# First-trip peeling of the output-projection loops, and a primed credit count for the down-projection PSUM banks

A Trainium2 kernel in raw Bass, reviewed for correctness before it was run.

## The reference

~~~python
import jax, jax.numpy as jnp
from jax import lax
import numpy as np
D_MODEL = 1024
BATCH = 1
SEQ = 2048
DEPTH = 1
DEC_BATCH = 1
DEC_SEQ = 64
PAST_LEN = 512
CHUNK = 64
QBLOCK = 128
HEAD_DIM = 64
N_HEADS = (D_MODEL // 2) // HEAD_DIM
N_KV_HEADS = 2
IDX_HEADS = 8
IDX_DIM = 32
TOPK_MAX = 256
MEM_TOKENS = 256
MEM_HEADS = 4
MEM_WIDTH = MEM_HEADS * HEAD_DIM
POOL_WIDTH = D_MODEL // 4
POOL_GROUPS = 4
POOL_WINDOWS = (2, 4, 8, 16)
POOL_HIST = 15
ATTN_WIDTH = N_HEADS * HEAD_DIM
MIX_WIDTH = POOL_WIDTH + ATTN_WIDTH + MEM_WIDTH
D_FF = 2816
CONV_W = 3
ROPE_THETA = 500000.0
ROT_DIM = HEAD_DIM // 4
IDX_ROT_DIM = IDX_DIM // 4
EPS = 1e-6
SPLITS = (POOL_WIDTH, N_HEADS * HEAD_DIM, N_KV_HEADS * HEAD_DIM, N_KV_HEADS * HEAD_DIM,
          IDX_HEADS * IDX_DIM, IDX_DIM, IDX_HEADS, MEM_WIDTH)
IN_WIDTH = sum(SPLITS)
kernel_name = "hybrid_pool_dsa_memory_streaming_step"
def rms_norm(x, g):
    xf = x.astype(jnp.float32)
    y = xf * lax.rsqrt(jnp.mean(xf * xf, axis=-1, keepdims=True) + EPS)
    return (y * g.astype(jnp.float32)).astype(x.dtype)
def partial_rope(x, pos, rot_dim):
    half = rot_dim // 2
    inv = ROPE_THETA ** (-jnp.arange(half, dtype=jnp.float32) / half)
    ang = pos.astype(jnp.float32)[:, None] * inv[None, :]
    cos = jnp.cos(ang)[:, None, :]
    sin = jnp.sin(ang)[:, None, :]
    xr = x[..., :rot_dim].astype(jnp.float32)
    x1, x2 = xr[..., :half], xr[..., half:]
    rot = jnp.concatenate([x1 * cos - x2 * sin, x2 * cos + x1 * sin], axis=-1)
    return jnp.concatenate([rot.astype(x.dtype), x[..., rot_dim:]], axis=-1)
def project(x, pos, lw):
    B, T, _ = x.shape
    n = rms_norm(x, lw['norm1'])
    proj = n @ lw['w_in']
    cuts = [int(c) for c in np.cumsum(SPLITS)[:-1]]
    u, q, k, v, qi, ki, wi, qm = jnp.split(proj, cuts, axis=-1)
    q = partial_rope(rms_norm(q.reshape(B, T, N_HEADS, HEAD_DIM), lw['q_norm']), pos, ROT_DIM)
    k = partial_rope(rms_norm(k.reshape(B, T, N_KV_HEADS, HEAD_DIM), lw['k_norm']), pos, ROT_DIM)
    v = v.reshape(B, T, N_KV_HEADS, HEAD_DIM)
    qi = partial_rope(qi.reshape(B, T, IDX_HEADS, IDX_DIM), pos, IDX_ROT_DIM) * (IDX_DIM ** -0.5)
    ki = partial_rope(ki.reshape(B, T, 1, IDX_DIM), pos, IDX_ROT_DIM)[:, :, 0]
    wi = wi * (IDX_HEADS ** -0.5)
    qm = rms_norm(qm.reshape(B, T, MEM_HEADS, HEAD_DIM), lw['mem_q_norm'])
    return u, q, k, v, qi, ki, wi, qm
def pool_mixer(u, hist, pos0, lw):
    B, T, W = u.shape
    ext = jnp.concatenate([hist, u], axis=1)
    extf = ext.astype(jnp.float32)
    cs = jnp.concatenate([jnp.zeros((B, 1, W), jnp.float32), jnp.cumsum(extf, axis=1)], axis=1)
    pos = pos0 + jnp.arange(T)
    gw = W // POOL_GROUPS
    means = []
    for g, w in enumerate(POOL_WINDOWS):
        c0, c1 = g * gw, (g + 1) * gw
        s = cs[:, POOL_HIST + 1:POOL_HIST + 1 + T, c0:c1] - cs[:, POOL_HIST + 1 - w:POOL_HIST + 1 - w + T, c0:c1]
        cnt = jnp.minimum(w, pos + 1).astype(jnp.float32)[None, :, None]
        means.append(s / cnt)
    z = (jnp.concatenate(means, axis=-1) - u.astype(jnp.float32)).reshape(B, T, POOL_GROUPS, gw)
    y = jnp.einsum('btgc,gcd->btgd', z, lw['pool_w'].astype(jnp.float32)).reshape(B, T, W)
    y = y * lw['pool_scale'].astype(jnp.float32)
    return y.astype(u.dtype), ext[:, -POOL_HIST:]
def dsa_block(q, qi, wi, limit, k, v, ki, top_k):
    B, T = q.shape[0], q.shape[1]
    L = k.shape[1]
    s = jnp.einsum('bthd,bsd->bths', qi.astype(jnp.float32), ki.astype(jnp.float32))
    score = jnp.einsum('bth,bths->bts', wi.astype(jnp.float32), jax.nn.relu(s))
    visible = jnp.arange(L)[None, :] < limit[:, None]
    score = jnp.where(visible[None], score, -jnp.inf)
    top_val, top_idx = lax.top_k(score, top_k)
    valid = jnp.isfinite(top_val)
    take = jax.vmap(lambda rows, idx: rows[idx])
    k_sel = take(k, top_idx).astype(jnp.float32)
    v_sel = take(v, top_idx).astype(jnp.float32)
    qg = q.reshape(B, T, N_KV_HEADS, N_HEADS // N_KV_HEADS, HEAD_DIM).astype(jnp.float32)
    logits = jnp.einsum('btjgd,btnjd->btjgn', qg, k_sel) * (HEAD_DIM ** -0.5)
    logits = jnp.where(valid[:, :, None, None, :], logits, -jnp.inf)
    p = jax.nn.softmax(logits, axis=-1)
    o = jnp.einsum('btjgn,btnjd->btjgd', p, v_sel)
    return o.reshape(B, T, N_HEADS * HEAD_DIM).astype(q.dtype)
def dsa_prompt(q, qi, wi, k, v, ki, top_k):
    B, S = q.shape[0], q.shape[1]
    nb = S // QBLOCK
    def blocks(a):
        return jnp.swapaxes(a.reshape((B, nb, QBLOCK) + a.shape[2:]), 0, 1)
    limit = ((jnp.arange(S) // CHUNK + 1) * CHUNK).reshape(nb, QBLOCK)
    out = lax.map(lambda a: dsa_block(a[0], a[1], a[2], a[3], k, v, ki, top_k),
                  (blocks(q), blocks(qi), blocks(wi), limit))
    return jnp.swapaxes(out, 0, 1).reshape(B, S, N_HEADS * HEAD_DIM)
def memory_kv(mem, lw):
    B, M, _ = mem.shape
    m = rms_norm(mem, lw['mem_norm'])
    mk = rms_norm((m @ lw['w_mem_k']).reshape(B, M, MEM_HEADS, HEAD_DIM), lw['mem_k_norm'])
    mv = (m @ lw['w_mem_v']).reshape(B, M, MEM_HEADS, HEAD_DIM)
    return mk, mv
def mem_attend(qm, mk, mv):
    B, T = qm.shape[0], qm.shape[1]
    logits = jnp.einsum('bthd,bmhd->bhtm', qm.astype(jnp.float32), mk.astype(jnp.float32)) * (HEAD_DIM ** -0.5)
    p = jax.nn.softmax(logits, axis=-1)
    o = jnp.einsum('bhtm,bmhd->bthd', p, mv.astype(jnp.float32))
    return o.reshape(B, T, MEM_WIDTH).astype(qm.dtype)
def out_and_ffn(x, a_pool, a_attn, a_mem, conv_hist, lw):
    h = x + jnp.concatenate([a_pool, a_attn, a_mem], axis=-1) @ lw['w_out']
    n = rms_norm(h, lw['norm2'])
    up = n @ lw['w_up']
    T = up.shape[1]
    ext = jnp.concatenate([conv_hist, up], axis=1)
    c = lw['conv_b']
    for j in range(CONV_W):
        c = c + ext[:, j:j + T] * lw['conv_w'][j]
    g, val = jnp.split(c, 2, axis=-1)
    y = h + (jax.nn.silu(g) * val) @ lw['w_down']
    return y, ext[:, -(CONV_W - 1):]
def prompt_layer(x, mem, lw):
    B, S, _ = x.shape
    pos = jnp.arange(S)
    u, q, k, v, qi, ki, wi, qm = project(x, pos, lw)
    a_pool, pool_state = pool_mixer(u, jnp.zeros((B, POOL_HIST, POOL_WIDTH), x.dtype), 0, lw)
    a_attn = dsa_prompt(q, qi, wi, k, v, ki, min(TOPK_MAX, S // 4))
    mk, mv = memory_kv(mem, lw)
    a_mem = mem_attend(qm, mk, mv)
    y, conv_state = out_and_ffn(x, a_pool, a_attn, a_mem,
                                jnp.zeros((B, CONV_W - 1, 2 * D_FF), x.dtype), lw)
    return y, (k, v, ki, mk, mv, pool_state, conv_state)
def sample_layer(x, ck, cv, cki, cmk, cmv, cpool, cconv, lw):
    B, T, _ = x.shape
    P = ck.shape[1]
    pos = P + jnp.arange(T)
    u, q, k, v, qi, ki, wi, qm = project(x, pos, lw)
    a_pool, pool_state = pool_mixer(u, cpool, P, lw)
    L = P + T
    k_all = jnp.concatenate([ck, k], axis=1)
    v_all = jnp.concatenate([cv, v], axis=1)
    ki_all = jnp.concatenate([cki, ki], axis=1)
    a_attn = dsa_block(q, qi, wi, jnp.full((T,), L, jnp.int32), k_all, v_all, ki_all, min(TOPK_MAX, L // 4))
    a_mem = mem_attend(qm, cmk, cmv)
    y, conv_state = out_and_ffn(x, a_pool, a_attn, a_mem, cconv, lw)
    return y, (k, v, ki, pool_state, conv_state)
def setup_inputs(seed: int = 0) -> dict:
    key = jax.random.key(seed)
    ks = jax.random.split(key, 32)
    f32 = jnp.float32
    def nrm(k, shape, scale=1.0):
        return jax.random.normal(k, shape, f32) * scale
    def gain(k, shape):
        return 1.0 + 0.02 * jax.random.normal(k, shape, f32)
    gw = POOL_WIDTH // POOL_GROUPS
    return {
        "x_prompt": nrm(ks[0], (BATCH, SEQ, D_MODEL)),
        "x_sample": nrm(ks[1], (DEC_BATCH, DEC_SEQ, D_MODEL)),
        "mem_prompt": nrm(ks[2], (BATCH, MEM_TOKENS, D_MODEL)),
        "cache_k": nrm(ks[3], (DEPTH, DEC_BATCH, PAST_LEN, N_KV_HEADS, HEAD_DIM)),
        "cache_v": nrm(ks[4], (DEPTH, DEC_BATCH, PAST_LEN, N_KV_HEADS, HEAD_DIM)),
        "cache_kidx": nrm(ks[5], (DEPTH, DEC_BATCH, PAST_LEN, IDX_DIM)),
        "cache_mem_k": nrm(ks[6], (DEPTH, DEC_BATCH, MEM_TOKENS, MEM_HEADS, HEAD_DIM)),
        "cache_mem_v": nrm(ks[7], (DEPTH, DEC_BATCH, MEM_TOKENS, MEM_HEADS, HEAD_DIM)),
        "state_pool": nrm(ks[8], (DEPTH, DEC_BATCH, POOL_HIST, POOL_WIDTH)),
        "state_ffn_conv": nrm(ks[9], (DEPTH, DEC_BATCH, CONV_W - 1, 2 * D_FF)),
        "norm1": gain(ks[10], (DEPTH, D_MODEL)),
        "w_in": nrm(ks[11], (DEPTH, D_MODEL, IN_WIDTH), D_MODEL ** -0.5),
        "q_norm": gain(ks[12], (DEPTH, HEAD_DIM)),
        "k_norm": gain(ks[13], (DEPTH, HEAD_DIM)),
        "pool_w": nrm(ks[14], (DEPTH, POOL_GROUPS, gw, gw), gw ** -0.5),
        "pool_scale": 1.0 + 0.1 * jax.random.normal(ks[15], (DEPTH, POOL_WIDTH), f32),
        "mem_norm": gain(ks[16], (DEPTH, D_MODEL)),
        "w_mem_k": nrm(ks[17], (DEPTH, D_MODEL, MEM_WIDTH), D_MODEL ** -0.5),
        "w_mem_v": nrm(ks[18], (DEPTH, D_MODEL, MEM_WIDTH), D_MODEL ** -0.5),
        "mem_q_norm": gain(ks[19], (DEPTH, HEAD_DIM)),
        "mem_k_norm": gain(ks[20], (DEPTH, HEAD_DIM)),
        "w_out": nrm(ks[21], (DEPTH, MIX_WIDTH, D_MODEL), MIX_WIDTH ** -0.5),
        "norm2": gain(ks[22], (DEPTH, D_MODEL)),
        "w_up": nrm(ks[23], (DEPTH, D_MODEL, 2 * D_FF), D_MODEL ** -0.5),
        "conv_w": nrm(ks[24], (DEPTH, CONV_W, 2 * D_FF), CONV_W ** -0.5),
        "conv_b": nrm(ks[25], (DEPTH, 2 * D_FF), 0.01),
        "w_down": nrm(ks[26], (DEPTH, D_FF, D_MODEL), D_FF ** -0.5),
    }
def reference(x_prompt, x_sample, mem_prompt, cache_k, cache_v, cache_kidx, cache_mem_k, cache_mem_v,
              state_pool, state_ffn_conv, norm1, w_in, q_norm, k_norm, pool_w, pool_scale, mem_norm,
              w_mem_k, w_mem_v, mem_q_norm, mem_k_norm, w_out, norm2, w_up, conv_w, conv_b, w_down):
    xp = x_prompt
    xs = x_sample
    p_states = []
    s_states = []
    for l in range(DEPTH):
        lw = {'norm1': norm1[l], 'w_in': w_in[l], 'q_norm': q_norm[l], 'k_norm': k_norm[l],
              'pool_w': pool_w[l], 'pool_scale': pool_scale[l], 'mem_norm': mem_norm[l],
              'w_mem_k': w_mem_k[l], 'w_mem_v': w_mem_v[l], 'mem_q_norm': mem_q_norm[l],
              'mem_k_norm': mem_k_norm[l], 'w_out': w_out[l], 'norm2': norm2[l], 'w_up': w_up[l],
              'conv_w': conv_w[l], 'conv_b': conv_b[l], 'w_down': w_down[l]}
        xp, st_p = prompt_layer(xp, mem_prompt, lw)
        p_states.append(st_p)
        xs, st_s = sample_layer(xs, cache_k[l], cache_v[l], cache_kidx[l], cache_mem_k[l], cache_mem_v[l],
                                state_pool[l], state_ffn_conv[l], lw)
        s_states.append(st_s)
    k_p, v_p, kidx_p, memk_p, memv_p, pool_p, conv_p = [jnp.stack(z) for z in zip(*p_states)]
    k_s, v_s, kidx_s, pool_s, conv_s = [jnp.stack(z) for z in zip(*s_states)]
    return (xp, xs, k_p, v_p, kidx_p, memk_p, memv_p, pool_p, conv_p, k_s, v_s, kidx_s, pool_s, conv_s)
_drawn_inputs = setup_inputs
def setup_inputs(seed=0):
    import zlib
    import numpy as np
    out = dict(_drawn_inputs(seed))
    spreads = {}
    factors = {'norm1': 2.824,
     'q_norm': 8.0,
     'k_norm': 2.813,
     'mem_norm': 2.847,
     'mem_q_norm': 8.0,
     'mem_k_norm': 2.954,
     'norm2': 2.816,
     'conv_b': 8.0,
     'state_pool': 2.867}
    for name, (base, spread) in spreads.items():
        noise = np.random.default_rng([zlib.crc32(name.encode()), seed]).standard_normal(out[name].shape)
        drawn = base * np.exp(spread * noise) if base else spread * noise
        out[name] = __import__('jax').numpy.asarray(drawn.astype(out[name].dtype))
    for name, factor in factors.items():
        out[name] = (out[name] * factor).astype(out[name].dtype)
    return out
~~~

## The kernel before

This version passed the check below.

Parts that the change does not touch are left out, as marked.

~~~python
import numpy as np
from contextlib import ExitStack
import concourse.bass as bass
import concourse.mybir as mybir
from concourse.alu_op_type import AluOpType as ALU
F32, F32R, I32 = mybir.dt.float32, mybir.dt.float32r, mybir.dt.int32
ACT = mybir.ActivationFunctionType
AX = mybir.AxisListType
P = 128
D, SEQ, TS, PAST = 1024, 2048, 64, 512
ROWS = SEQ + TS
KC = D // P
NB = SEQ // P
HD, NH, NKV = 64, 8, 2
GQ = NH // NKV
IH, ID = 8, 32
MT, MH = 256, 4
PW, PG, HIST = 256, 4, 15
WINDOWS = (2, 4, 8, 16)
FF = 2816
FT = FF // P
CHUNK = 64
EPS = 1e-6
U0, Q0, K0, V0, QI0, KI0, WI0, QM0, INW = 0, 256, 768, 896, 1024, 1280, 1312, 1320, 1576
GROUPS = ((0, 512), (512, 1024), (1024, 1320), (1320, 1576))
LS = PAST + TS
TOPK_P, TOPK_S = min(256, SEQ // 4), min(256, LS // 4)
SLOT_Q, SLOT_QI, SLOT_QM, SLOT_K, SLOT_KI = 0, 8, 16, 20, 22
NSLOT = 23
MASKED = -1.0e30
UNSEEN, TAKEN, TAKEN_BELOW = -2.0e38, -3.0e38, -2.5e38
class Steps:
    def __init__(self, eng, sem, done=0):
        self.eng, self.sem, self.done = eng, sem, done
    def step(self, instruction):
        instruction.then_inc(self.sem, 1)
        self.done = self.done + 1
        self.eng.wait_ge(self.sem, self.done)
RSQRT_SEED = 1597463007.0
def rsqrt(dve, st, r, v, t, signal=None):
    st.step(dve.tensor_scalar(r.bitcast(I32), v.bitcast(I32), -0.5, RSQRT_SEED, ALU.mult, ALU.add))
    for i in range(4):
# ... lines 43 to 53 left out
class Pool_:
    def __init__(self, nc, ctx, tag):
        self.nc, self.ctx, self.tag = nc, ctx, tag
    def sb(self, name, shape, dt=F32):
        return self.ctx.enter_context(self.nc.sbuf_tensor(f"{self.tag}_{name}", shape, dt))
    def ps(self, name, shape, dt=F32):
        return self.ctx.enter_context(self.nc.psum_tensor(f"{self.tag}_{name}", shape, dt))
    def sem(self, name):
        return self.ctx.enter_context(self.nc.semaphore(f"{self.tag}_{name}"))
# ... lines 63 to 69 left out
def phase_memory(nc, t, keep):
    with ExitStack() as ctx:
# ... lines 72 to 92 left out
        LOADS = 11
# ... lines 94 to 126 left out
        def _(act):
# ... lines 128 to 133 left out
            for i in range(2):
                act.wait_ge(xt, i + 1)
                if i:
                    act.wait_ge(product, i)
                for h in range(2):
                    ins = act.activation(xhi[:, 4 * h:4 * h + 4, :], ps_x[:, 512 * h:512 * h + 512].rearrange("p (c n) -> p c n", n=P), ACT.Copy)
                ins.then_inc(x_hi, 1)
        @block.tensor
        def _(pe):
            pe.wait_ge(ident_ready, 1)
            pe.wait_ge(loaded, 16 * LOADS)
            for i in range(2):
# ... lines 146 to 150 left out
                pe.wait_ge(x_lo, i + 1)
                pe.wait_ge(w_lo, KC)
                for c in range(KC):
                    for n, (a, b) in enumerate(((xhi, whi), (xhi, wlo), (xlo, whi))):
                        ins = pe.matmul(ps_kv[:, i, :], a[:, c, :], b[:, c, :], start=(c == 0 and n == 0), stop=(c == KC - 1 and n == 2))
                ins.then_inc(product, 1)
            for g in range(7):
                pe.wait_ge(stacked, (1, 2, 3, 4, 5, 5, 6)[g])
                if g >= 2:
                    pe.wait_ge(kept, g - 1)
                for s in range(4):
                    ins = pe.transpose(ps_t[:, g % 2, P * s:P * s + P], stack[:, 4 * g + s, :].bitcast(F32), ident[:, :])
                ins.then_inc(turned, 1)
        @block.vector
        def _(dve):
# ... lines 166 to 169 left out
            for c in range(KC):
                dve.wait_ge(w_hi, c + 1)
                dve.scalar_tensor_tensor(wlo[:, c, :], wraw[:, c, :], gain[:, c:c + 1], whi[:, c, :].bitcast(F32),
                                         ALU.mult, ALU.subtract).then_inc(w_lo, 1)
            for i in range(2):
                dve.wait_ge(x_hi, i + 1)
# ... lines 176 to 179 left out
            for i in range(2):
                dve.wait_ge(product, i + 1)
                st.step(dve.tensor_scalar(kv[:, i, :], ps_kv[:, i, :], rs[:, i:i + 1], None, ALU.mult))
                keys = kv[:, i, 0:256].rearrange("p (h d) -> p h d", d=HD)
# ... lines 184 to 196 left out
            for g in range(7):
# ... lines 198 to 205 left out
                else:
                    ins = dve.tensor_copy(keep["kisT"][:, 0:512], ps_t[:, g % 2, :])
                ins.then_inc(kept, 1)
            dve.wait_ge(kept, 7)
def split_rows(dve, st, out, x, n, signal=None):
    st.step(dve.tensor_copy(out[:, :, 0:n], x))
    last = dve.tensor_tensor(out[:, :, n:2 * n], x, out[:, :, 0:n].bitcast(F32), ALU.subtract)
    if signal is not None:
        last.then_inc(signal, 1)
def split_index(dve, st, out, x, key, signal=None):
    hi, lo = ((0, 2), (1, 3)) if key else ((0, 1), (2, 3))
    part = lambda n: out[:, :, ID * n:ID * n + ID]
# ... lines 218 to 224 left out
def phase_project(nc, t, keep):
    with ExitStack() as ctx:
# ... lines 227 to 257 left out
        NCONST = 12
        STORES = 3
        N_T = 8
        def pipeline(main=None, prepare=None, turn=None, finish=None, loop=None, steps=None):
            stages = [s or (lambda *_: None) for s in (main, prepare, turn, finish)]
            def call(stage, n, u, i):
# ... lines 264 to 299 left out
        def _(sp):
# ... lines 301 to 315 left out
            for c in range(KC):
                if c >= 2:
                    sp.wait_ge(w_lo, c - 1)
                sp.dma_start(wraw[:, c % 2, :], t["w_in"].rearrange("l (c p) n -> c p (l n)", p=P)[c]).then_inc(w_loaded[c % 2], 16)
            def rows_of(name, n, T, width):
# ... lines 321 to 344 left out
        def _(pool):
            pool.memset(pool_w[:, :, :], 0.0).then_inc(cleared, 1)
            pool.memset(u_old_s[:, :], 0.0).then_inc(cleared, 1)
            def load(n, u, T, i, first=False):
                if not first:
                    pool.wait_ge(xt, n - 1)
# ... lines 351 to 366 left out
        def _(act):
# ... lines 368 to 379 left out
            def scale(n, u, T, i):
# ... lines 381 to 385 left out
                for g, (a, b) in enumerate(GROUPS):
                    act.wait_ge(product, 4 * n + g + 1)
                    act.activation(pr[0:T, u, a:b], ps_g[0:T, g, 0:b - a], ACT.Identity, scale=rs[0:T, u:u + 1]).then_inc(product_read, 1)
            def place(n, u, T, i):
# ... lines 390 to 398 left out
        def _(pe):
# ... lines 400 to 406 left out
            def product_of(n, u, T, i):
                pe.wait_ge(x_lo, n + 1)
                if isinstance(n, int) and n == 0:
                    pe.wait_ge(w_lo, KC)
                for g, (a, b) in enumerate(GROUPS):
                    if not (isinstance(n, int) and n == 0):
                        pe.wait_ge(product_read, 4 * (n - 1) + g + 1)
                    for c in range(KC):
                        for k, (p, q) in enumerate(((xhi, whi), (xhi, wlo), (xlo, whi))):
                            ins = pe.matmul(ps_g[0:T, g, 0:b - a], p[:, c, 0:T], q[:, c, a:b], start=(c == 0 and k == 0), stop=(c == KC - 1 and k == 2))
                    ins.then_inc(product, 1)
            def turn_stack(n, u, T, i):
                pe.wait_ge(prepared, n + 1)
# ... lines 420 to 443 left out
        def _(dve):
# ... lines 445 to 452 left out
            for c in range(KC):
                dve.wait_ge(w_hi, c + 1)
                dve.scalar_tensor_tensor(wlo[:, c, :], wraw[:, c % 2, :], gain[:, c:c + 1], whi[:, c, :].bitcast(F32),
                                         ALU.mult, ALU.subtract).then_inc(w_lo, 1)
            def turn(n, u, T, i):
                dve.wait_ge(squares, n + 1)
# ... lines 459 to 473 left out
            def prepare(n, u, T, i):
# ... lines 475 to 495 left out
                w_at = keep["w8"][0:T, bass.ds(n, 1), :].rearrange("p n h -> p (n h)")
                dve.tensor_scalar(w_at, row[:, WI0:QM0], (IH * ID) ** -0.5, None, ALU.mult).then_inc(heads_ready, 1)
                split_rows(dve, st, stack[0:T, SLOT_Q:SLOT_Q + 8, :], heads[:, 0:8, :], HD)
                split_rows(dve, st, stack[0:T, SLOT_K:SLOT_K + 2, :], heads[:, 8:10, :], HD)
# ... lines 500 to 531 left out
BLOCKS = [Rows(n) for n in range(NB + 1)]
def phase_attend(nc, t, keep):
    with ExitStack() as ctx:
# ... lines 535 to 559 left out
        KEY_LOADS, Q_LOADS = 7, 5
        NHEADS = NH + 1
# ... lines 562 to 569 left out
        def logit_count(b, h, s):
            return NH * segs_before[b.n] + b.n + h * len(b.segs) + s
        def copy_groups(eng, e, b, h):
            count = len(b.groups) if h < NH else 2
            for g in range(count):
                index = group_index(b, h, g)
                if index % 2 != e:
                    continue
                eng.wait_ge(turned, index + 1)
                if h == 9:
                    tiles, dst = (4, 2)[g], rowsT[:, 4 * g:4 * g + (4, 2)[g], 0:b.T]
                    if b.n:
                        eng.wait_ge(stored, 16 * b.n)
                    pieces = [(P, dst, ps_p[:, e, 0:P * tiles])]
                else:
                    seq = NHEADS * b.n + h
                    if seq >= 2:
                        eng.wait_ge(pv_done, seq - 1 if h else seq)
                    tiles = b.groups[g] if h < NH else [(0, P)] * 4
                    full = sum(hi - lo == P for lo, hi in tiles)
# ... lines 590 to 599 left out
        def _(sp):
# ... lines 601 to 608 left out
            sp.dma_start(keep["vs"][0:TS, 4, :], t["new_v_sample"].rearrange("l b s h d -> (l b s) (h d)")).then_inc(keys_loaded, 16)
            def load(b):
                u = b.n % 2
                if b.n >= 2:
# ... lines 613 to 615 left out
                for lo, hi in ((0, HD), (HD, P)):
                    for a, slot, count in ((0, SLOT_Q, 8), (8, SLOT_QM, 4)):
                        sp.dma_start(qb[lo:hi, u, a:a + count, 0:b.T].bitcast(F32), src[P - hi:P - lo, slot:slot + count, 0:b.T]).then_inc(q_loaded[u], 16)
            load(BLOCKS[0])
            load(BLOCKS[1])
            for b in BLOCKS:
                for g in range(2):
                    e, count = bank_reads(group_index(b, 9, g))
                    sp.wait_ge(copied[e], count)
                sp.dma_start(t["mixT"][PW:D, b.at:b.at + b.T].rearrange("(c p) n -> p c n", p=P), rowsT[:, :, 0:b.T]).then_inc(stored, 16)
                if b.n + 2 <= NB:
# ... lines 627 to 637 left out
        def _(pe):
# ... lines 639 to 684 left out
            def turn_group(index, pieces, T):
                e, count = bank_reads(index)
                if count > 1:
                    pe.wait_ge(copied[e], count - 1)
                for i, (src, width) in enumerate(pieces):
                    ins = pe.transpose(ps_p[0:width, e, P * i:P * i + T], src, ident[0:T, 0:T])
                ins.then_inc(turned, 1)
            def head_values(b, h):
# ... lines 693 to 702 left out
                def multiply(g):
                    e, count = bank_reads(group_index(b, h, g))
                    pe.wait_ge(copied[e], count)
                    if g == 0 and h % GQ == 0:
                        pe.wait_ge(rows_ready, 3 * b.n + h // GQ)
# ... lines 708 to 774 left out
        def _(dve):
            st = Steps(dve, dve_steps)
            def pick(b, part):
                T, S = b.T, b.S
# ... lines 779 to 805 left out
            def mask_logits(b, h):
                u, T = b.n % 2, b.T
                first = logit_count(b, h, 0)
                if h == NH:
# ... lines 810 to 813 left out
                    dve.wait_ge(masked, first + 1)
                    dve.tensor_scalar(neg[0:T, u, 8:12], neg[0:T, u, 8:12], -1.0, None, ALU.mult).then_inc(neg_ready, 1)
                    return
                if h >= 2 or b.n:
# ... lines 818 to 824 left out
                for s, (lo, hi) in enumerate(b.segs):
                    dve.wait_ge(logits, first + s + 1)
                    dve.tensor_tensor_reduce(probs[0:T, h % 2, lo:hi], ps_l[0:T, (first + s) % 2, 0:hi - lo], mask[0:T, u, lo:hi],
                                             1.0, -3.0e38, ALU.add, ALU.max, peaks[0:T, h % 2, s:s + 1]).then_inc(masked, 1)
                dve.wait_ge(masked, first + len(b.segs))
                st.step(dve.tensor_reduce(neg[0:T, u, h:h + 1], peaks[0:T, h % 2, 0:len(b.segs)], AX.X, ALU.max))
                dve.tensor_scalar(neg[0:T, u, h:h + 1], neg[0:T, u, h:h + 1], -1.0, None, ALU.mult).then_inc(neg_ready, 1)
            def divide(b, q):
                u, T = b.n % 2, b.T
# ... lines 834 to 849 left out
            for b in BLOCKS:
                mask_logits(b, 0)
                for h in range(NHEADS):
                    if h + 1 < NHEADS:
                        mask_logits(b, h + 1)
                    if h < 8 and not b.sample:
                        pick(BLOCKS[b.n + 1], h)
                    copy_groups(dve, 1, b, h)
                    if h in (3, 7, 8):
                        divide(b, h // GQ)
                copy_groups(dve, 1, b, 9)
HALF = ROWS // 2
NS, SUB = 3, HALF // 3
PROMPT_1 = SEQ - HALF
EDGES = [(a, min(a + P, HALF)) for a in range(0, HALF, P)]
def row_tiles(ch, starts):
    tiles = []
    cuts = sorted(set(starts) | ({PROMPT_1} if ch else set()) | {HALF})
    for lo, hi in zip(cuts[:-1], cuts[1:]):
        for a in range(lo, hi, P):
            w = min(P, hi - a)
            sample = ch == 1 and a >= PROMPT_1
            tiles.append((a, w, "sample" if sample else "prompt", a - PROMPT_1 if sample else HALF * ch + a))
    return tiles
def phase_mix(nc, t, ch, ident, ones, hT, nhi, nlo):
    with ExitStack() as ctx:
        m = Pool_(nc, ctx, f"mix{ch}")
        wraw = m.sb("wraw", [P, 2, KC, P])
        whi, wlo = m.sb("whi", [P, 2, KC, P], F32R), m.sb("wlo", [P, 2, KC, P], F32R)
        tiles = row_tiles(ch, [SUB * s for s in range(NS)])
        xs = m.sb("xs", [P, 2, len(tiles), P])
        sq, acc = m.sb("sq", [P, 2, HALF]), m.sb("acc", [P, HALF])
        gain = m.sb("gain", [P, KC])
        ss, rs, tmp = m.sb("ss", [P, len(EDGES)]), m.sb("rs", [P, len(EDGES)]), m.sb("tmp", [P, len(EDGES)])
        diag = m.sb("diag", [P, len(EDGES), P])
        ps_h, ps_n = m.ps("ps_h", [P, 2, NS, 512]), m.ps("ps_n", [P, 512])
        pair = lambda name: [m.sem(f"{name}{u}") for u in range(2)]
        mixed, mix_hi, mix_lo, gain_loaded = m.sem("mixed"), m.sem("mix_hi"), m.sem("mix_lo"), m.sem("gain_loaded")
        w_loaded, x_loaded, w_lo, product, kept, added = (pair(n) for n in ("w_loaded", "x_loaded", "w_lo", "product", "kept", "added"))
        summed, scaled, spread, normed, n_hi = (m.sem(n) for n in ("summed", "scaled", "spread", "normed", "n_hi"))
        pool_steps, dve_steps = m.sem("pool"), m.sem("dve")
        block = ctx.enter_context(nc.Block())
        @block.sync
        def _(sp):
            for k in range(KC):
                sp.dma_start(nlo[:, k, :].bitcast(F32), t["mixT"][P * k:P * k + P, HALF * ch:HALF * ch + HALF]).then_inc(mixed, 16)
            sp.dma_start(gain[:, :], t["norm2"].rearrange("l (c p) -> p (l c)", p=P), allow_slow_non_contiguous=True).then_inc(gain_loaded, 16)
            with sp.Fori(0, KC // 2) as i:
                for u in range(2):
                    cols = bass.ds((2 * i + u) * P, P)
                    sp.wait_ge(w_lo[u], i)
                    sp.dma_start(wraw[:, u, :, :], t["w_out"].rearrange("l (c p) n -> p (l c) n", p=P)[:, :, cols]).then_inc(w_loaded[u], 16)
                    sp.wait_ge(product[u], i)
                    for r, (_, w, kind, row) in enumerate(tiles):
                        sp.dma_start(xs[0:w, u, r, :], t[f"x_{kind}"][0, row:row + w, cols]).then_inc(x_loaded[u], 16)
        @block.gpsimd
        def _(pool):
            with pool.Fori(0, KC // 2) as i:
                for u in range(2):
                    pool.wait_ge(w_loaded[u], 16 * (i + 1))
                    pool.wait_ge(product[u], i)
                    one = ones[:, 0:1].unsqueeze(1).broadcast_to([P, KC, P])
                    pool.tensor_tensor(whi[:, u, :, :], wraw[:, u, :, :], one, ALU.mult).then_inc(pool_steps, 1)
                    pool.wait_ge(pool_steps, 2 * i + u + 1)
                    pool.tensor_tensor(wlo[:, u, :, :], wraw[:, u, :, :], whi[:, u, :, :].bitcast(F32), ALU.subtract).then_inc(w_lo[u], 1)
        @block.tensor
        def _(pe):
            with pe.Fori(0, KC // 2) as i:
                for u in range(2):
                    pe.wait_ge(w_lo[u], i + 1)
                    pe.wait_ge(kept[u], i)
                    for k in range(KC):
                        pe.wait_ge(mix_lo, k + 1)
                        for n, (a, b) in enumerate(((whi, nhi), (whi, nlo), (wlo, nhi))):
                            for s in range(NS):
                                pe.matmul(ps_h[:, u, s, 0:SUB], a[:, u, k, :], b[:, k, SUB * s:SUB * s + SUB], start=(k == 0 and n == 0), stop=False)
                    pe.wait_ge(x_loaded[u], 16 * len(tiles) * (i + 1))
                    for r, (col, w, _, _) in enumerate(tiles):
                        s, o = col // SUB, col % SUB
                        ins = pe.matmul(ps_h[:, u, s, o:o + w], xs[0:w, u, r, :], ident[0:w, 0:w], start=False, stop=(o + w == SUB))
                    ins.then_inc(product[u], 1)
            for u in range(2):
                pe.wait_ge(added[u], KC // 2)
            for j, (lo, hi) in enumerate(EDGES):
                ins = pe.matmul(ps_n[0:hi - lo, j:j + 1], acc[:, lo:hi], ones[:, 0:1], start=True, stop=True)
            ins.then_inc(summed, 1)
            pe.wait_ge(scaled, 1)
            wide = ps_h[:, 0, :, :].rearrange("p s n -> p (s n)")
            for j, (lo, hi) in enumerate(EDGES):
                ins = pe.matmul(wide[:, lo:hi], ones[0:hi - lo, :], diag[0:hi - lo, j, 0:hi - lo], start=True, stop=True)
            ins.then_inc(spread, 1)
        @block.scalar
        def _(act):
            for k in range(KC):
                act.wait_ge(mixed, 16 * KC)
                act.activation(nhi[:, k, :], nlo[:, k, :].bitcast(F32), ACT.Copy).then_inc(mix_hi, 1)
            with act.Fori(0, KC // 2) as i:
                for u in range(2):
                    act.wait_ge(product[u], i + 1)
                    act.wait_ge(added[u], i)
                    src = ps_h[:, u, :, 0:SUB]
                    act.activation(sq[:, u, :].rearrange("p (s n) -> p s n", s=NS), src, ACT.Square)
                    act.activation(hT[:, bass.ds(2 * i + u, 1), :].rearrange("p c (s n) -> p (c s) n", s=NS), src, ACT.Copy).then_inc(kept[u], 1)
            for c in range(KC):
                act.wait_ge(normed, c + 1)
                act.activation(nhi[:, c, :], sq[:, c % 2, :], ACT.Copy).then_inc(n_hi, 1)
        @block.vector
        def _(dve):
            st = Steps(dve, dve_steps)
            st.step(dve.memset(acc[:, :], 0.0))
            st.step(dve.memset(ss[:, :], 1.0))
            for k in range(KC):
                dve.wait_ge(mix_hi, k + 1)
                dve.tensor_tensor(nlo[:, k, :], nlo[:, k, :].bitcast(F32), nhi[:, k, :].bitcast(F32), ALU.subtract).then_inc(mix_lo, 1)
            with dve.Fori(0, KC // 2) as i:
                for u in range(2):
                    dve.wait_ge(kept[u], i + 1)
                    if u:
                        dve.wait_ge(added[0], i + 1)
                    else:
                        dve.wait_ge(added[1], i)
                    dve.tensor_tensor(acc[:, :], acc[:, :], sq[:, u, :], ALU.add).then_inc(added[u], 1)
            full = HALF // P
            dve.wait_ge(summed, 1)
            dve.tensor_scalar(ss[:, 0:full], ps_n[:, 0:full], 1.0 / D, EPS, ALU.mult, ALU.add)
            rest = HALF - P * full
            st.step(dve.tensor_scalar(ss[0:rest, full:full + 1], ps_n[0:rest, full:full + 1], 1.0 / D, EPS, ALU.mult, ALU.add))
            rsqrt(dve, st, rs[:, :], ss[:, :], tmp[:, :])
            for j in range(len(EDGES)):
                ins = dve.tensor_scalar(diag[:, j, :], ident[:, :], rs[:, j:j + 1], None, ALU.mult)
            ins.then_inc(scaled, 1)
            dve.wait_ge(spread, 1)
# ... lines 982 to 993 left out
def phase_feed(nc, t, ch, ident, ones, hT, nhi, nlo, conv, hist):
    with ExitStack() as ctx:
        m = Pool_(nc, ctx, f"ffn{ch}")
        raw_up, raw_down = m.sb("raw_up", [P, 2, KC, 2 * P]), m.sb("raw_down", [P, 2, D])
        up_hi, up_lo = m.sb("up_hi", [P, 4, KC, P], F32R), m.sb("up_lo", [P, 4, KC, P], F32R)
        down_hi, down_lo = m.sb("down_hi", [P, 2, D], F32R), m.sb("down_lo", [P, 2, D], F32R)
        a_hi, a_lo = m.sb("a_hi", [P, 2, HALF], F32R), m.sb("a_lo", [P, 2, HALF], F32R)
        up = m.sb("up", [P, HALF + 4])
        gv = m.sb("gv", [P, 2, HALF])
        taps = m.sb("taps", [P, 8, 2])
        ps_u, ps_d = m.ps("ps_u", [P, 2, NS, 512]), m.ps("ps_d", [P, 2, 512])
        raw_loaded, down_loaded = [m.sem("raw_loaded0"), m.sem("raw_loaded1")], m.sem("down_loaded")
        up_ready, down_ready, unit_done, based = m.sem("up_ready"), m.sem("down_ready"), m.sem("unit_done"), m.sem("based")
        tap_ready, convolved, gated, a_full, a_high, a_ready = (m.sem(n) for n in ("tap_ready", "convolved", "gated", "a_full", "a_high", "a_ready"))
        partial, partial_read = [m.sem("partial0"), m.sem("partial1")], [m.sem("partial_read0"), m.sem("partial_read1")]
        pool_steps, dve_steps, hist_moved = m.sem("pool"), m.sem("dve"), m.sem("hist_moved")
        y_turned, y_kept, stored = m.sem("y_turned"), m.sem("y_kept"), [m.sem("stored0"), m.sem("stored1")]
        NIT = FT // 2
        runs = [(0, HALF, 2)] if ch == 0 else [(0, PROMPT_1, 2), (PROMPT_1, HALF, 4)]
        out_tiles = row_tiles(ch, [0])
        first = lambda it: isinstance(it, int) and it == 0
        def iterations(eng, body, steps=None):
            start = steps.done if steps else 0
            body(0)
            per = steps.done - start if steps else 0
            with eng.Fori(1, NIT) as it:
                if steps:
                    steps.done = start + it * per
                body(it)
            if steps:
                steps.done = start + NIT * per
        block = ctx.enter_context(nc.Block())
        @block.sync
        def _(sp):
            def load(it):
                for half in range(2):
                    if not first(it):
                        sp.wait_ge(up_ready, 4 * it - 1 + half)
                    src = t["w_up"].rearrange("l (c p) (h n) -> p (l h) c n", p=P, h=2)[:, half, :, bass.ds(it * (2 * P), 2 * P)]
                    sp.dma_start(raw_up[:, half, :, :], src).then_inc(raw_loaded[half], 16)
                if not first(it):
                    sp.wait_ge(down_ready, it)
                sp.dma_start(raw_down[:, :, :], t["w_down"].rearrange("l (f p) d -> p (l f) d", p=P)[:, bass.ds(it * 2, 2), :]).then_inc(down_loaded, 16)
            iterations(sp, load)
            for i, (_, w, kind, row) in enumerate(out_tiles):
                sp.wait_ge(y_kept, i + 1)
                sp.dma_start(t[f"y_{kind}"][0, row:row + w, :], gv[0:w, i % 2, 0:D]).then_inc(stored[i % 2], 16)
            sp.wait_ge(stored[0], 16 * ((len(out_tiles) + 1) // 2))
            sp.wait_ge(stored[1], 16 * (len(out_tiles) // 2))
        @block.gpsimd
        def _(pool):
            st = Steps(pool, pool_steps)
            def split(hi, lo, raw, ready):
                st.step(pool.tensor_tensor(hi, raw, ones[:, 0:1].unsqueeze(1).broadcast_to(list(raw.shape)), ALU.mult))
                pool.tensor_tensor(lo, raw, hi.bitcast(F32), ALU.subtract).then_inc(ready, 1)
            def body(it):
                for q in range(4):
                    e, half = q // 2, q % 2
                    pool.wait_ge(raw_loaded[half], 16 * (it + 1))
                    if not first(it):
                        pool.wait_ge(unit_done, 4 * it - 3 + q)
                    split(up_hi[:, q], up_lo[:, q], raw_up[:, half, :, P * e:P * e + P], up_ready)
                pool.wait_ge(down_loaded, 16 * (it + 1))
                if not first(it):
                    for u in range(2):
                        pool.wait_ge(partial[u], it * (KC * NS // 2))
                split(down_hi[:, :, :], down_lo[:, :, :], raw_down[:, :, :], down_ready)
            iterations(pool, body, steps=st)
        @block.tensor
        def _(pe):
            def unit(it, q):
                half = q % 2
                pe.wait_ge(up_ready, 4 * it + q + 1)
                if not (first(it) and q < 2):
                    pe.wait_ge(based, 4 * it + q - 1)
                for k in range(KC):
                    for n, (a, b) in enumerate(((up_hi, nhi), (up_hi, nlo), (up_lo, nhi))):
                        for s in range(NS):
                            ins = pe.matmul(ps_u[:, half, s, 0:SUB], a[:, q, k, :], b[:, k, SUB * s:SUB * s + SUB],
                                            start=(k == 0 and n == 0), stop=(k == KC - 1 and n == 2))
                ins.then_inc(unit_done, 1)
            def down(it):
                pe.wait_ge(a_ready, 2 * it + 2)
                pe.wait_ge(down_ready, it + 1)
                for j in range(KC * NS):
                    c, s = j // NS, j % NS
                    if not (first(it) and j < 2):
                        pe.wait_ge(partial_read[j % 2], it * (KC * NS // 2) + j // 2)
                    for e in range(2):
                        for n, (a, b) in enumerate(((down_hi, a_hi), (down_hi, a_lo), (down_lo, a_hi))):
                            ins = pe.matmul(ps_d[:, j % 2, 0:SUB], a[:, e, P * c:P * c + P], b[:, e, SUB * s:SUB * s + SUB],
                                            start=(e == 0 and n == 0), stop=(e == 1 and n == 2))
                    ins.then_inc(partial[j % 2], 1)
            for q in range(4):
                unit(0, q)
            with pe.Fori(1, NIT) as it:
                unit(it, 0)
                down(it - 1)
                for q in range(1, 4):
                    unit(it, q)
            down(NIT - 1)
            for u in range(2):
                pe.wait_ge(partial_read[u], NIT * KC * NS // 2)
            pe.wait_ge(based, 4 * NIT)
            for i, (col, w, _, _) in enumerate(out_tiles):
                if i >= 2:
                    pe.wait_ge(y_kept, i - 1)
                for c in range(KC):
                    ins = pe.transpose(ps_u[0:w, i % 2, c // 4, P * (c % 4):P * (c % 4) + P], hT[:, c, col:col + w], ident[:, :])
                ins.then_inc(y_turned, 1)
        @block.scalar
        def _(act):
            def body(it):
                act.wait_ge(tap_ready, it + 1)
                for q in range(4):
                    e, half = q // 2, q % 2
                    act.wait_ge(unit_done, 4 * it + q + 1)
                    if not (first(it) and q == 0):
                        act.wait_ge(convolved, 4 * it + q)
                    for lo, hi, shift in runs:
# ... lines 1114 to 1117 left out
                        if a < hi:
                            act.activation(up[:, a + shift:hi + shift], ps_u[:, half, a // SUB, a % SUB:(hi - 1) % SUB + 1], ACT.Copy)
                    if not (first(it) and q < 2):
                        act.wait_ge(a_ready, 2 * it + e)
                    act.activation(gv[:, half, :].rearrange("p (s n) -> p s n", s=NS), ps_u[:, half, :, 0:SUB], ACT.Identity,
                                   scale=taps[:, 4 + half, e:e + 1], bias=taps[:, 6 + half, e:e + 1]).then_inc(based, 1)
                    act.wait_ge(convolved, 4 * it + q + 1)
                    if half == 0:
                        act.activation(gv[:, 0, :], gv[:, 0, :], ACT.Silu).then_inc(gated, 1)
                    else:
                        act.wait_ge(a_full, 2 * it + e + 1)
                        act.activation(a_hi[:, e, :], gv[:, 1, :], ACT.Copy).then_inc(a_high, 1)
            iterations(act, body)
            for i, (_, w, _, _) in enumerate(out_tiles):
                act.wait_ge(y_turned, i + 1)
                if i >= 2:
                    act.wait_ge(stored[i % 2], 16 * (i // 2))
                act.activation(gv[0:w, i % 2, 0:D].rearrange("p (s n) -> p s n", s=2), ps_u[0:w, i % 2, 0:2, :], ACT.Copy).then_inc(y_kept, 1)
        @block.vector
        def _(dve):
            st = Steps(dve, dve_steps)
            tails = [(0, HALF + 2)] if ch == 0 else [(0, PROMPT_1 + 2), (1, HALF + 4)]
            def hist_at(which, it, q):
                return hist[which][:, :, bass.ds(it * 2 + (FT * (q % 2) + q // 2), 1)].rearrange("p j f -> p (j f)")
            def body(it):
                dve.tensor_copy(taps[:, :, :], conv[:, :, bass.ds(it * 2, 2)]).then_inc(tap_ready, 1)
                dve.wait_ge(tap_ready, it + 1)
                for q in range(4):
                    e, half = q // 2, q % 2
                    if not (first(it) and q == 0):
                        dve.wait_ge(convolved, 4 * it + q)
                    for which, (lo, _, shift) in enumerate(runs):
# ... lines 1150 to 1152 left out
                    for j in (1, 0):
                        for lo, hi, shift in runs:
                            ins = dve.scalar_tensor_tensor(gv[:, half, lo:hi], up[:, lo + shift + j - 2:hi + shift + j - 2], taps[:, 2 * j + half, e:e + 1],
                                                           gv[:, half, lo:hi], ALU.mult, ALU.add)
                            if j:
                                st.step(ins)
# ... lines 1159 to 1161 left out
                    if half:
# ... lines 1163 to 1167 left out
                        dve.wait_ge(a_ready, 2 * it + e + 1)
                    if q == 0 and not first(it):
                        add(it - 1)
            def add(it):
                for j in range(KC * NS):
                    c, s = j // NS, j % NS
                    dve.wait_ge(partial[j % 2], it * (KC * NS // 2) + (j // 2 + 1))
                    at = hT[:, c, SUB * s:SUB * s + SUB]
                    dve.tensor_tensor(at, at, ps_d[:, j % 2, 0:SUB], ALU.add).then_inc(partial_read[j % 2], 1)
            iterations(dve, body, steps=st)
            add(NIT - 1)
def load_conv(nc, t, ident, ones, conv, hist):
    with ExitStack() as ctx:
        m = Pool_(nc, ctx, "conv")
        FU = 2 * FT
        rows = m.sb("rows", [P, 2, P])
        before = m.sb("before", [2 * FU, P])
        ps = m.ps("ps", [P, 3, 512])
        loaded, turned, done = m.sem("loaded"), m.sem("turned"), m.sem("done")
        block = ctx.enter_context(nc.Block())
        src_w = t["conv_w"].rearrange("l j (f p) -> (l j f) p", p=P)
# ... lines 1189 to 1202 left out
        def _(dve):
            dve.wait_ge(turned, 3)
            for n in range(2):
                dve.tensor_copy(conv[:, 4 * n:4 * n + 4, :].rearrange("p j f -> p (j f)"), ps[:, n, 0:2 * FU]).then_inc(done, 1)
            dve.tensor_copy(hist[1][:, :, :].rearrange("p j f -> p (j f)"), ps[:, 2, 0:2 * FU]).then_inc(done, 1)
            dve.memset(hist[0][:, :, :], 0.0).then_inc(done, 1)
            dve.memset(ones[:, :], 1.0).then_inc(done, 1)
            dve.wait_ge(done, 5)
def store_conv(nc, t, ident, hist):
    with ExitStack() as ctx:
        m = Pool_(nc, ctx, "tail")
        FU = 2 * FT
# ... lines 1215 to 1223 left out
        def _(dve):
            dve.wait_ge(turned, 2)
            dve.tensor_copy(rows[:, :, :], ps[:, :, 0:P]).then_inc(kept, 1)
        @block.sync
        def _(sp):
            sp.wait_ge(kept, 1)
            for n, kind in enumerate(("prompt", "sample")):
                sp.dma_start(t[f"new_conv_{kind}"].rearrange("l b j (f p) -> (l b j f) p", p=P), rows[:, n, :]).then_inc(stored, 16)
            sp.wait_ge(stored, 32)
OUTPUTS = (
# ... lines 1234 to 1240 left out
def program(nc, t):
    t["sT"] = nc.dram_tensor("scratch_sT", (NB + 1, P, NSLOT * P), F32).ap()
    t["mixT"] = nc.dram_tensor("scratch_mixT", (D, ROWS), F32).ap()
    with ExitStack() as ctx:
        ident = ctx.enter_context(nc.sbuf_tensor("ident", [P, P], F32))
# ... lines 1246 to 1289 left out
def kernel(**inputs):
# ... lines 1291 to 1294 left out
    for name, a in list(inputs.items()) + list(constants().items()):
        a = np.ascontiguousarray(a)
        arrays[f"in_{name}"] = a
        t[name] = nc.dram_tensor(f"in_{name}", a.shape, mybir.dt.from_np(a.dtype), kind="ExternalInput").ap()
    for name, shape in OUTPUTS:
        t[name] = nc.dram_tensor(f"out_{name}", shape, F32, kind="ExternalOutput").ap()
# ... lines 1301 to 1304 left out
~~~

## The change

The loops of `phase_mix` are rewritten so that trip 0 is emitted as straight code with a constant index and only trips 1 and up run under `Fori`. Waits that trip 0 would meet with a count of zero are then simply not emitted. The helpers `first` and `iterations` move to module level, so `phase_mix` and `phase_feed` share them. In `phase_feed`, two tiny VectorE memsets give `partial_read` one starting credit per bank, so the down projection can use one wait formula on every trip, including where the trip index is `it - 1`.

~~~diff
--- before.py
+++ after.py
@@ -861,8 +861,20 @@
 HALF = ROWS // 2
 NS, SUB = 3, HALF // 3
 PROMPT_1 = SEQ - HALF
 EDGES = [(a, min(a + P, HALF)) for a in range(0, HALF, P)]
+def first(i):
+    return isinstance(i, int) and i == 0
+def iterations(eng, body, count, steps=None):
+    start = steps.done if steps else 0
+    body(0)
+    per = steps.done - start if steps else 0
+    with eng.Fori(1, count) as i:
+        if steps:
+            steps.done = start + i * per
+        body(i)
+    if steps:
+        steps.done = start + count * per
 def row_tiles(ch, starts):
     tiles = []
     cuts = sorted(set(starts) | ({PROMPT_1} if ch else set()) | {HALF})
     for lo, hi in zip(cuts[:-1], cuts[1:]):
@@ -893,32 +905,38 @@
         def _(sp):
             for k in range(KC):
                 sp.dma_start(nlo[:, k, :].bitcast(F32), t["mixT"][P * k:P * k + P, HALF * ch:HALF * ch + HALF]).then_inc(mixed, 16)
             sp.dma_start(gain[:, :], t["norm2"].rearrange("l (c p) -> p (l c)", p=P), allow_slow_non_contiguous=True).then_inc(gain_loaded, 16)
-            with sp.Fori(0, KC // 2) as i:
+            def load(i):
                 for u in range(2):
                     cols = bass.ds((2 * i + u) * P, P)
-                    sp.wait_ge(w_lo[u], i)
+                    if not first(i):
+                        sp.wait_ge(w_lo[u], i)
                     sp.dma_start(wraw[:, u, :, :], t["w_out"].rearrange("l (c p) n -> p (l c) n", p=P)[:, :, cols]).then_inc(w_loaded[u], 16)
-                    sp.wait_ge(product[u], i)
+                    if not first(i):
+                        sp.wait_ge(product[u], i)
                     for r, (_, w, kind, row) in enumerate(tiles):
                         sp.dma_start(xs[0:w, u, r, :], t[f"x_{kind}"][0, row:row + w, cols]).then_inc(x_loaded[u], 16)
+            iterations(sp, load, KC // 2)
         @block.gpsimd
         def _(pool):
-            with pool.Fori(0, KC // 2) as i:
+            def split(i):
                 for u in range(2):
                     pool.wait_ge(w_loaded[u], 16 * (i + 1))
-                    pool.wait_ge(product[u], i)
+                    if not first(i):
+                        pool.wait_ge(product[u], i)
                     one = ones[:, 0:1].unsqueeze(1).broadcast_to([P, KC, P])
                     pool.tensor_tensor(whi[:, u, :, :], wraw[:, u, :, :], one, ALU.mult).then_inc(pool_steps, 1)
                     pool.wait_ge(pool_steps, 2 * i + u + 1)
                     pool.tensor_tensor(wlo[:, u, :, :], wraw[:, u, :, :], whi[:, u, :, :].bitcast(F32), ALU.subtract).then_inc(w_lo[u], 1)
+            iterations(pool, split, KC // 2)
         @block.tensor
         def _(pe):
-            with pe.Fori(0, KC // 2) as i:
+            def columns(i):
                 for u in range(2):
                     pe.wait_ge(w_lo[u], i + 1)
-                    pe.wait_ge(kept[u], i)
+                    if not first(i):
+                        pe.wait_ge(kept[u], i)
                     for k in range(KC):
                         pe.wait_ge(mix_lo, k + 1)
                         for n, (a, b) in enumerate(((whi, nhi), (whi, nlo), (wlo, nhi))):
                             for s in range(NS):
@@ -927,8 +945,9 @@
                     for r, (col, w, _, _) in enumerate(tiles):
                         s, o = col // SUB, col % SUB
                         ins = pe.matmul(ps_h[:, u, s, o:o + w], xs[0:w, u, r, :], ident[0:w, 0:w], start=False, stop=(o + w == SUB))
                     ins.then_inc(product[u], 1)
+            iterations(pe, columns, KC // 2)
             for u in range(2):
                 pe.wait_ge(added[u], KC // 2)
             for j, (lo, hi) in enumerate(EDGES):
                 ins = pe.matmul(ps_n[0:hi - lo, j:j + 1], acc[:, lo:hi], ones[:, 0:1], start=True, stop=True)
@@ -942,15 +961,17 @@
         def _(act):
             for k in range(KC):
                 act.wait_ge(mixed, 16 * KC)
                 act.activation(nhi[:, k, :], nlo[:, k, :].bitcast(F32), ACT.Copy).then_inc(mix_hi, 1)
-            with act.Fori(0, KC // 2) as i:
+            def keep(i):
                 for u in range(2):
                     act.wait_ge(product[u], i + 1)
-                    act.wait_ge(added[u], i)
+                    if not first(i):
+                        act.wait_ge(added[u], i)
                     src = ps_h[:, u, :, 0:SUB]
                     act.activation(sq[:, u, :].rearrange("p (s n) -> p s n", s=NS), src, ACT.Square)
                     act.activation(hT[:, bass.ds(2 * i + u, 1), :].rearrange("p c (s n) -> p (c s) n", s=NS), src, ACT.Copy).then_inc(kept[u], 1)
+            iterations(act, keep, KC // 2)
             for c in range(KC):
                 act.wait_ge(normed, c + 1)
                 act.activation(nhi[:, c, :], sq[:, c % 2, :], ACT.Copy).then_inc(n_hi, 1)
         @block.vector
@@ -960,16 +981,17 @@
             st.step(dve.memset(ss[:, :], 1.0))
             for k in range(KC):
                 dve.wait_ge(mix_hi, k + 1)
                 dve.tensor_tensor(nlo[:, k, :], nlo[:, k, :].bitcast(F32), nhi[:, k, :].bitcast(F32), ALU.subtract).then_inc(mix_lo, 1)
-            with dve.Fori(0, KC // 2) as i:
+            def add(i):
                 for u in range(2):
                     dve.wait_ge(kept[u], i + 1)
                     if u:
                         dve.wait_ge(added[0], i + 1)
-                    else:
+                    elif not first(i):
                         dve.wait_ge(added[1], i)
                     dve.tensor_tensor(acc[:, :], acc[:, :], sq[:, u, :], ALU.add).then_inc(added[u], 1)
+            iterations(dve, add, KC // 2)
             full = HALF // P
             dve.wait_ge(summed, 1)
             dve.tensor_scalar(ss[:, 0:full], ps_n[:, 0:full], 1.0 / D, EPS, ALU.mult, ALU.add)
             rest = HALF - P * full
@@ -999,8 +1021,9 @@
         down_hi, down_lo = m.sb("down_hi", [P, 2, D], F32R), m.sb("down_lo", [P, 2, D], F32R)
         a_hi, a_lo = m.sb("a_hi", [P, 2, HALF], F32R), m.sb("a_lo", [P, 2, HALF], F32R)
         up = m.sb("up", [P, HALF + 4])
         gv = m.sb("gv", [P, 2, HALF])
+        idle = m.sb("idle", [P, 2])
         taps = m.sb("taps", [P, 8, 2])
         ps_u, ps_d = m.ps("ps_u", [P, 2, NS, 512]), m.ps("ps_d", [P, 2, 512])
         raw_loaded, down_loaded = [m.sem("raw_loaded0"), m.sem("raw_loaded1")], m.sem("down_loaded")
         up_ready, down_ready, unit_done, based = m.sem("up_ready"), m.sem("down_ready"), m.sem("unit_done"), m.sem("based")
@@ -1010,19 +1033,8 @@
         y_turned, y_kept, stored = m.sem("y_turned"), m.sem("y_kept"), [m.sem("stored0"), m.sem("stored1")]
         NIT = FT // 2
         runs = [(0, HALF, 2)] if ch == 0 else [(0, PROMPT_1, 2), (PROMPT_1, HALF, 4)]
         out_tiles = row_tiles(ch, [0])
-        first = lambda it: isinstance(it, int) and it == 0
-        def iterations(eng, body, steps=None):
-            start = steps.done if steps else 0
-            body(0)
-            per = steps.done - start if steps else 0
-            with eng.Fori(1, NIT) as it:
-                if steps:
-                    steps.done = start + it * per
-                body(it)
-            if steps:
-                steps.done = start + NIT * per
         block = ctx.enter_context(nc.Block())
         @block.sync
         def _(sp):
             def load(it):
@@ -1033,9 +1045,9 @@
                     sp.dma_start(raw_up[:, half, :, :], src).then_inc(raw_loaded[half], 16)
                 if not first(it):
                     sp.wait_ge(down_ready, it)
                 sp.dma_start(raw_down[:, :, :], t["w_down"].rearrange("l (f p) d -> p (l f) d", p=P)[:, bass.ds(it * 2, 2), :]).then_inc(down_loaded, 16)
-            iterations(sp, load)
+            iterations(sp, load, NIT)
             for i, (_, w, kind, row) in enumerate(out_tiles):
                 sp.wait_ge(y_kept, i + 1)
                 sp.dma_start(t[f"y_{kind}"][0, row:row + w, :], gv[0:w, i % 2, 0:D]).then_inc(stored[i % 2], 16)
             sp.wait_ge(stored[0], 16 * ((len(out_tiles) + 1) // 2))
@@ -1057,9 +1069,9 @@
                 if not first(it):
                     for u in range(2):
                         pool.wait_ge(partial[u], it * (KC * NS // 2))
                 split(down_hi[:, :, :], down_lo[:, :, :], raw_down[:, :, :], down_ready)
-            iterations(pool, body, steps=st)
+            iterations(pool, body, NIT, steps=st)
         @block.tensor
         def _(pe):
             def unit(it, q):
                 half = q % 2
@@ -1076,10 +1088,9 @@
                 pe.wait_ge(a_ready, 2 * it + 2)
                 pe.wait_ge(down_ready, it + 1)
                 for j in range(KC * NS):
                     c, s = j // NS, j % NS
-                    if not (first(it) and j < 2):
-                        pe.wait_ge(partial_read[j % 2], it * (KC * NS // 2) + j // 2)
+                    pe.wait_ge(partial_read[j % 2], it * (KC * NS // 2) + (j // 2 + 1))
                     for e in range(2):
                         for n, (a, b) in enumerate(((down_hi, a_hi), (down_hi, a_lo), (down_lo, a_hi))):
                             ins = pe.matmul(ps_d[:, j % 2, 0:SUB], a[:, e, P * c:P * c + P], b[:, e, SUB * s:SUB * s + SUB],
                                             start=(e == 0 and n == 0), stop=(e == 1 and n == 2))
@@ -1092,9 +1103,9 @@
                 for q in range(1, 4):
                     unit(it, q)
             down(NIT - 1)
             for u in range(2):
-                pe.wait_ge(partial_read[u], NIT * KC * NS // 2)
+                pe.wait_ge(partial_read[u], NIT * KC * NS // 2 + 1)
             pe.wait_ge(based, 4 * NIT)
             for i, (col, w, _, _) in enumerate(out_tiles):
                 if i >= 2:
                     pe.wait_ge(y_kept, i - 1)
@@ -1126,9 +1137,9 @@
                         act.activation(gv[:, 0, :], gv[:, 0, :], ACT.Silu).then_inc(gated, 1)
                     else:
                         act.wait_ge(a_full, 2 * it + e + 1)
                         act.activation(a_hi[:, e, :], gv[:, 1, :], ACT.Copy).then_inc(a_high, 1)
-            iterations(act, body)
+            iterations(act, body, NIT)
             for i, (_, w, _, _) in enumerate(out_tiles):
                 act.wait_ge(y_turned, i + 1)
                 if i >= 2:
                     act.wait_ge(stored[i % 2], 16 * (i // 2))
@@ -1173,9 +1184,11 @@
                     c, s = j // NS, j % NS
                     dve.wait_ge(partial[j % 2], it * (KC * NS // 2) + (j // 2 + 1))
                     at = hT[:, c, SUB * s:SUB * s + SUB]
                     dve.tensor_tensor(at, at, ps_d[:, j % 2, 0:SUB], ALU.add).then_inc(partial_read[j % 2], 1)
-            iterations(dve, body, steps=st)
+            for u in range(2):
+                dve.memset(idle[:, u:u + 1], 0.0).then_inc(partial_read[u], 1)
+            iterations(dve, body, NIT, steps=st)
             add(NIT - 1)
 def load_conv(nc, t, ident, ones, conv, hist):
     with ExitStack() as ctx:
         m = Pool_(nc, ctx, "conv")
~~~

## The check

The check is the build for the chip, then a run in the instruction-level simulator with its race detector on. The run must end, and the outputs must be finite and agree with the reference within bounds. The ways it can end:

A. it passes
B. a data race: two accesses to the same memory (SBUF, PSUM or DRAM) that nothing orders, a PSUM bank conflict among them
C. a semaphore race: a wait that different increments can meet, or an increment or clear that is not ordered with a wait and can change what the wait sees
D. deadlock or hang: instructions wait on each other for ever, whether the build finds the cycle, the simulator stops, or the run times out
E. NaN or inf turns up in an output or on the way
F. wrong values: finite, but they differ from the reference by more than the check allows
G. a read of memory that was never written or still holds another tile's data, or an access out of bounds
H. the build refuses the kernel: no space, an operand or instruction that the hardware rules do not allow, or a check of the builder such as low-precision accumulation
I. the chip stops the program with an error

## The review, before the run

**`partial_read` credits (largest change of meaning).** Every increment comes from VectorE. There is one per semaphore from `dve.memset(idle[:, u:u + 1], 0.0).then_inc(partial_read[u], 1)`. Each call of `add` then gives 12 per semaphore, since KC*NS = 24 over two banks.
- TensorE now waits for `it * 12 + (j // 2 + 1)`. For it=0, j=0 and j=1 that is 1, which only the memset can supply.
- For j=2 it is 2, which needs the add of j=0 on that bank. For it=1, j=0 it is 13, the memset plus all 12 adds of trip 0.
- The bank is therefore rewritten only after its last reader, exactly as before.
- The total is 1 + 11*12 = 133, and the closing wait is `NIT * KC * NS // 2 + 1` = 133, so the output transposes still see the finished `hT`. Leaving 132 there would have released them one add early.

**Can TensorE and VectorE wait on each other for ever?** The memsets precede `iterations(dve, body, NIT, steps=st)` and wait on nothing, so the first credit always arrives. `add(it)` waits for `partial` to reach `it * 12 + j // 2 + 1`, and TensorE raises it after its own wait is met.

**Ambiguous increments.** The second increment of each `partial_read` needs `partial`, which TensorE raises only after it has passed the wait for 1. No wait can be met by a different increment. GpSimd's waits on `partial` are untouched, since that semaphore gets no credit.

**`idle`.** The two memsets write different columns and nobody reads them. TensorE waits on both increments. The tensor costs 8 bytes per partition. The visible tensors of `phase_feed` come to about 103 KB, and the shared ones to about 104 KB (three HALF*KC fp32 tensors plus small ones). That stays below the roughly 208 KiB usable according to the Trainium skill's SBUF page.

**Steps bookkeeping.** The memsets do not go through `st`, so `start` stays 0. `add`, which trip 0 skips, makes no `st` step, so `per` is still right. All four calls in `phase_feed` pass `NIT`; TensorE keeps its own `Fori(1, NIT)`.

**`phase_mix`, count by count.** Each removed wait asked for 0 on trip 0 and ordered nothing.
- `wraw`: overwritten on trip i after `w_lo[u]` ≥ i. GpSimd reads it after `16 * (i + 1)`, with one load in flight per semaphore.
- `xs`: reloaded after `product[u]` ≥ i. TensorE waits for all `16 * len(tiles) * (i + 1)`.
- `whi`/`wlo`: rewritten after `product[u]` ≥ i. `pool_steps` reaches `2 * i + u + 1`, with two increments per trip.
- `ps_h`: TensorE waits for `kept[u]` ≥ i. ScalarE's increment is on its second read, which completes after the first on the same engine.
- `sq`: ScalarE waits for `added[u]` ≥ i before overwriting.
- `acc`: its memset is waited for by `st.step`. Then u=0 of trip i waits for `added[1]` ≥ i, and u=1 for `added[0]` ≥ i+1. The `elif not first(i)` keeps that chain.
- After the loop TensorE wants `added[u]` ≥ 4, and there is one peeled increment plus three from `Fori(1, 4)`.

**Constant indices.** `bass.ds((2 * i + u) * P, P)` and `bass.ds(2 * i + u, 1)` now also take plain integers. `phase_feed` already used `bass.ds` that way in its peeled trip. The `"p c (s n) -> p (c s) n"` view has c of size 1 and stride HALF = 3*SUB, so it merges.

**Python scope.** `first` in `mask_logits` and the `first=False` argument in `phase_project` are local names. `keep`, `add`, `load` and `split` in `phase_mix` hide nothing that is used there. `ins` is set again after `columns` before its next use.

**Numerics and PSUM flags.** No operand, start flag or order of accumulation changes.

The place that deserves the least trust is the shifted `partial_read` count, in case an omitted line of `phase_feed` also waits on it. The visible users all agree.

Chances: A 93%, B 1.5%, C 1.5%, D 1.5%, E 0.3%, F 0.7%, G 0.5%, H 0.8%, I 0.2%.

Forecast: A.

## The result

The version passed the check.

## Why

The passing run shows that the build, the run in the simulator with its race detector on and the comparison were clean. The reasons below are read from the code; none of the slips was run.

**The credit and the shifted wait.** Inside TensorE's loop the old guard `first(it) and j < 2` could not fire. There `down` is called with `it - 1`, which is not a Python int if the `Fori` index is what `first` takes it to be. On the trip with `it` equal to 1, the first two groups therefore waited for 0. The new wait asks for `it * (KC * NS // 2) + (j // 2 + 1)`, so the smallest value is 1. The memset with `.then_inc(partial_read[u], 1)` supplies it.

Each later value is the credit plus the adds that must have finished. For j = 2 it is 2, the credit and the add of j = 0 on that bank. For the next trip's j = 0 it is 13, the credit and twelve adds. So a `ps_d` bank is overwritten only after VectorE has read it.

Two slips would have broken this:
- **Credit kept, old formula kept.** For j = 2, TensorE would wait for 1, which the memset alone meets. The matmul could write a bank that VectorE was still adding from, which is a race on PSUM.
- **New formula kept, memsets missing or placed after `iterations(dve, body, NIT, steps=st)`.** TensorE's wait for 1 stands before the matmuls that raise `partial`. VectorE's `dve.wait_ge(partial[j % 2], ...)` stands before the add that raises `partial_read`. TensorE would wait for that add and VectorE for those matmuls: a deadlock.

**The closing wait.** Each semaphore ends at 1 + 11 * 12 = 133, and `NIT * KC * NS // 2 + 1` is 133. With 132, the output transposes could have read `hT[:, 7, ...]` before the last add on each bank, which is a race in SBUF.

**One engine raises each `partial_read`.** The first add cannot raise it until `partial` is raised, and TensorE raises that only after it has passed the wait for 1. Memset and add therefore cannot stand in for each other.

**The peeled loops of `phase_mix`.** Each wait put under `not first(i)` asked for 0 on trip 0. The real ordering stays: `w_lo[u]` for `wraw`, `product[u]` for `xs`, `whi` and `wlo`, `kept[u]` for `ps_h`, `added[u]` for `sq`.

The `acc` chain needs most care. On trip 0, u = 1 still waits for `added[0]` at `i + 1`, and only u = 0 loses its wait, through `elif not first(i)`. Had both been dropped, the second add could have read `acc` with nothing ordering it after the first. Before u = 0, `st.step(dve.memset(acc[:, :], 0.0))` orders the initial zero.

**Hand-kept counts.** `pool.wait_ge(pool_steps, 2 * i + u + 1)` gives 1 and 2 on the peeled trip and 3 and 4 on the next, matching one counted increment per half. VectorE's `add` in `phase_mix` makes no `st` step, so calling `iterations` without `steps` leaves `st.done` correct. In `phase_feed` the memsets bypass `st` too.

**What the evidence does not settle.** Both versions passed, so the run does not show that the waits for 0 did any harm or that their removal saves time. Several lines of `phase_feed` are left out. The change does not touch them, and the passes of the two versions are the evidence on those.

## On a chip

No run on a chip is shown, so time and chip behaviour are open. The Trainium skill's PSUM page says that the hardware does not stall colliding accesses to one bank and quadrant but raises an error, so on a chip too the `ps_d` banks depend on the `partial` and `partial_read` counts in the code.

## The review in hindsight

The forecast was right. The step that decided it was putting numbers on `partial_read`: 1 from the memset for the first group on each bank, 13 for the next trip's first group, 133 at the end against a closing wait of 133. Checking that the memsets stand before `iterations(dve, body, NIT, steps=st)` and wait on nothing closed the deadlock, and showing that the first add can come only after TensorE has passed the wait for 1, with VectorE the one visible source of increments, closed the semaphore race.

One real weakness is the space argument. It set "about 103 KB" and "about 104 KB" against "roughly 208 KiB" without converting. With the shapes of the shared tensors inferred from their uses, the sums come to roughly 207,000 bytes against about 212,800, so the margin is only about 6 KB by that count. A shorter argument starts from the earlier version, which passed: the change adds one tensor of 8 bytes of data per partition, so a little spare room has to be shown.

The review also did not remark that the old guard in `down` could not fire for `it - 1`, which is why the first in-loop trip waited for 0. That does not touch the forecast.

## What to carry to other kernels

When a semaphore is given a starting credit, add it to every wait on that semaphore, the closing one included, and compare the value of the closing wait with the total of increments. Check that the instruction giving the credit stands before anything on its engine that could wait on the other side. When a first trip is peeled, confirm that each dropped wait asked for 0 there, and keep those that order one half of the same trip after the other.
